# A change to a kernel

A Trainium2 kernel in raw Bass. Each change is traced through the code before it is run; then its result is given, and at the end why.

## The inputs

From the reference program:

~~~python
D_MODEL = 2048
BATCH = 1
SEQ = 256
DEPTH = 2
MEM_LEN = 256
HEAD_DIM = 128
N_MIX_HEADS = 12
N_MEM_HEADS = 4
MIX_WIDTH = N_MIX_HEADS * HEAD_DIM
MEM_WIDTH = N_MEM_HEADS * HEAD_DIM
CAT_WIDTH = MIX_WIDTH + MEM_WIDTH
Q_LORA = 512
KV_LORA = 512
QK_NOPE = 128
QK_ROPE = 64
V_HEAD = HEAD_DIM
ROPE_THETA = 10000.0
Q_BLOCK = 128
MLA_MIX_IN = Q_LORA + KV_LORA + QK_ROPE
MLA_IN = MLA_MIX_IN + MEM_WIDTH
CONV_WIDTH = 4
CHUNK = 64
GDN_MIX_IN = 4 * MIX_WIDTH + 2 * N_MIX_HEADS
GDN_IN = GDN_MIX_IN + MEM_WIDTH
D_FF = 4 * D_MODEL
ALPHA = (2 * DEPTH) ** 0.25
BETA_INIT = (8 * DEPTH) ** -0.25
N_MLA = (DEPTH + 1) // 2
N_GDN = DEPTH // 2
LN_EPS = 1e-5
RMS_EPS = 1e-6
kernel_name = "hybrid_mla_gdn_deepnorm_memory"
_drawn_inputs = setup_inputs
def setup_inputs(seed: int = 0) -> dict:
    key = jax.random.key(seed)
    ks = jax.random.split(key, 24)
    f32 = jnp.float32
    nrm = lambda k, shape, scale: jax.random.normal(k, shape, f32) * scale
    gain = lambda k, shape: 1.0 + 0.02 * jax.random.normal(k, shape, f32)
    offset = jax.random.randint(ks[2], (BATCH, 1), 0, 1024, dtype=jnp.int32)
    positions = (offset + jnp.arange(SEQ, dtype=jnp.int32)[None, :]).astype(jnp.int32)
    dt = jnp.exp(jax.random.uniform(ks[11], (N_GDN, N_MIX_HEADS), f32, np.log(1e-3), np.log(1e-1)))
    return {
        "x": jax.random.normal(ks[0], (BATCH, SEQ, D_MODEL), f32),
        "mem": jax.random.normal(ks[1], (BATCH, MEM_LEN, D_MODEL), f32),
        "positions": positions,
        "mla_w_in": nrm(ks[3], (N_MLA, D_MODEL, MLA_IN), D_MODEL ** -0.5),
        "mla_q_norm": gain(ks[4], (N_MLA, Q_LORA)),
        "mla_w_uq": nrm(ks[5], (N_MLA, Q_LORA, N_MIX_HEADS * (QK_NOPE + QK_ROPE)), Q_LORA ** -0.5),
        "mla_kv_norm": gain(ks[6], (N_MLA, KV_LORA)),
        "mla_w_ukv": nrm(ks[7], (N_MLA, KV_LORA, N_MIX_HEADS * (QK_NOPE + V_HEAD)), KV_LORA ** -0.5),
        "gdn_w_in": nrm(ks[8], (N_GDN, D_MODEL, GDN_IN), D_MODEL ** -0.5),
        "gdn_conv": nrm(ks[9], (N_GDN, CONV_WIDTH, 3 * MIX_WIDTH), CONV_WIDTH ** -0.5),
        "gdn_a_log": jnp.log(jax.random.uniform(ks[10], (N_GDN, N_MIX_HEADS), f32, 1.0, 16.0)),
        "gdn_dt_bias": dt + jnp.log(-jnp.expm1(-dt)),
        "gdn_o_norm": gain(ks[12], (N_GDN, HEAD_DIM)),
        "mem_w_kv": nrm(ks[13], (DEPTH, D_MODEL, 2 * MEM_WIDTH), D_MODEL ** -0.5),
        "w_out": nrm(ks[14], (DEPTH, CAT_WIDTH, D_MODEL), CAT_WIDTH ** -0.5 * BETA_INIT),
        "ln1_g": gain(ks[15], (DEPTH, D_MODEL)),
        "ln1_b": nrm(ks[16], (DEPTH, D_MODEL), 0.02),
        "mlp_w1": nrm(ks[17], (DEPTH, D_MODEL, D_FF), D_MODEL ** -0.5),
        "mlp_w2": nrm(ks[18], (DEPTH, D_FF, D_MODEL), D_FF ** -0.5 * BETA_INIT),
        "ln2_g": gain(ks[19], (DEPTH, D_MODEL)),
        "ln2_b": nrm(ks[20], (DEPTH, D_MODEL), 0.02),
    }
def setup_inputs(seed=0):
    import zlib
    import numpy as np
    out = dict(_drawn_inputs(seed))
    spreads = {}
    factors = {'mla_q_norm': 8.0,
     'mla_kv_norm': 8.0,
     'gdn_o_norm': 29.021,
     'mem': 3.629,
     'mem_w_kv': 3.543}
    for name, (base, spread) in spreads.items():
        noise = np.random.default_rng([zlib.crc32(name.encode()), seed]).standard_normal(out[name].shape)
        drawn = base * np.exp(spread * noise) if base else spread * noise
        out[name] = __import__('jax').numpy.asarray(drawn.astype(out[name].dtype))
    for name, factor in factors.items():
        out[name] = (out[name] * factor).astype(out[name].dtype)
    return out
~~~

## The kernel

This version passes the check below. Parts that the changes do not touch are left out, as marked.

~~~python
from contextlib import ExitStack
import numpy as np
import concourse.bass as bass
from concourse import mybir
F32 = mybir.dt.float32
F32R = mybir.dt.float32r
BF16 = mybir.dt.bfloat16
I32 = mybir.dt.int32
ACT = mybir.ActivationFunctionType
ALU = mybir.AluOpType
AX = mybir.AxisListType
P = 128
D = 2048
S = 256
TT = S // P
KT = D // P
NH = 12
NM = 4
MIXW = NH * P
LORA = 512
ROPE = 64
# ... lines 22 to 33 left out
CK = 2
CN = 512
PANEL = KT // CK
GROUPS = FF // D
UP = D // CN
GCH = 2 * UP * PANEL
# ... lines 40 to 42 left out
NC = S // CHUNK
# ... lines 44 to 49 left out
STAGES = [
    ("memk0", 1, PANEL), ("memv0", 1, PANEL), ("cq", 1, PANEL), ("ckv", 1, PANEL), ("kr", 1, 1),
    ("qm0", 1, PANEL), ("qrope", 2, 2), ("qnope", 3, 2), ("knope", 3, 2), ("v", 3, 2),
    ("out0", UP, PANEL), ("mlp0", 2 * UP * GROUPS, PANEL),
    ("memk1", 1, PANEL), ("memv1", 1, PANEL), ("ab", 1, 1),
    *[(f"{n}{g}", 1, PANEL) for g in range(HG) for n in "qkvz"],
    ("qm1", 1, PANEL), ("out1", UP, PANEL), ("mlp1", 2 * UP * GROUPS, PANEL),
# ... lines 57 to 60 left out
    at, n = {}, 0
    for name, k in stages:
        at[name] = n
        n += k
    return at, n
# ... lines 66 to 71 stand in the diff
    pass
def place(nc):
    b = Buffers()
    base = 16640
    end = 229344
    def at(name, shape, dt, offset):
        size = int(np.prod(shape[1:])) * (2 if dt == BF16 else 4)
        assert offset + size <= end, name
        buffer = nc.alloc_sbuf_tensor_at(name, shape, dt, offset=offset)
        return buffer, offset + (size + 31) // 32 * 32
    b.raw, o = at("raw", [P, NRAW, CK, CN], F32, base)
    b.whi, o = at("whi", [P, NSPLIT, CK, CN], F32R, o)
    b.wlo, o = at("wlo", [P, NSPLIT, CK, CN], F32R, o)
    x_region = o
    b.xh, o = at("xh", [P, KT, S], F32R, o)
    b.xl, o = at("xl", [P, KT, S], F32R, o)
    h_region = o
    b.hh, o = at("hh", [P, KT, S], F32R, o)
    b.hl, o = at("hl", [P, KT, S], F32R, o)
# ... lines 91 to 93 left out
    b.causal, o = at("causal", [P, TT, S], BF16, o)
# ... lines 95 to 104 left out
    b.xf, o = at("xf", [P, 2, 2 * S], F32, o)
    b.km, o = at("km", [P, NM, S], F32, o)
# ... lines 107 to 131 left out
    b.kb, o = at("kb", quad, F32, o)
# ... lines 133 to 143 left out
    b.orow = b.kb
    b.tg = b.nt
    b.aq = b.dt
    b.cv, r = at("cv", [P, GH, S], F32, h_region + 12 * S * 4)
    b.th, r = at("th", [P, GH, S], F32, h_region + KT * S * 4 + 12 * S * 4)
    b.ch, o = at("ch", [P, 8, S], F32R, stage)
# ... lines 150 to 156 stand in the diff
    b.ang, o = at("ang", [P, TT, HR], F32, o)
    b.turns, o = at("turns", [P, 2, TT, HR], F32, o)
    b.arg, o = at("arg", [P, 2, TT, HR], F32, o)
    b.trig, o = at("trig", [P, 2, TT, HR], F32, o)
# ... lines 161 to 165 left out
    b.krow, r = at("krow", [P, TT, ROPE], F32, r)
    b.krot, r = at("krot", [P, TT, 2, ROPE], F32, r)
    b.rtmp, r = at("rtmp", [P, 4, NH // 2 * HR * 2], F32, r)
    b.vrows, r = at("vrows", [P, TT, MIXW], F32, x_region)
    b.qrrow, r = at("qrrow", [P, TT, NH, ROPE], F32, r)
    b.qrt, r = at("qrt", [P, NH // 2, S], F32, r)
    b.prob, r = at("prob", [P, 2, TT, S], F32, r)
    b.probt, r = at("probt", [P, 2, 2 * S], F32, r)
    assert r <= h_region
    b.relu, o = at("relu", [P, 2, UP * S], F32, stage)
# ... lines 176 to 178 left out
class Semaphores:
    def __init__(self, signal):
# ... lines 181 to 186 left out
        self.chunk_used = signal("chunk_used")
# ... lines 188 to 203 left out
        self.z_ready = signal("z_ready")
# ... lines 205 to 217 left out
        self.c_rs = signal("c_rs")
        self.c_norm = signal("c_norm")
        self.kr_rows = signal("kr_rows")
        self.trig_set = signal("trig_set")
# ... lines 222 to 227 stand in the diff
        self.ab_rows = signal("ab_rows")
        self.g_raw = signal("g_raw")
        self.e_raw = signal("e_raw")
        self.l_raw = signal("l_raw")
# ... lines 232 to 296 left out
        self.o_lo = signal("o_lo")
        self.raw_ready = [self.raw_ready0, self.raw_ready1, self.raw_ready2, self.raw_ready3]
def build(nc, x, mem, positions_, mla_w_in, mla_q_norm, mla_w_uq, mla_kv_norm, mla_w_ukv, gdn_w_in, gdn_conv,
          gdn_a_log, gdn_dt_bias, gdn_o_norm, mem_w_kv, w_out, ln1_g, ln1_b, mlp_w1, mlp_w2, ln2_g, ln2_b, out):
    with ExitStack() as ctx:
        b = place(nc)
        sem = Semaphores(lambda name: ctx.enter_context(nc.semaphore(name)))
        panel_ps = [ctx.enter_context(nc.psum_tensor(f"panel{i}", [P, 2, 512], F32)) for i in range(2)]
        turn_ps = [ctx.enter_context(nc.psum_tensor(f"turn{i}", [P, 512], F32)) for i in range(2)]
        pt_ps = ctx.enter_context(nc.psum_tensor("pt", [P, 512], F32))
# ... lines 307 to 316 left out
        def _(sp):
            def load(c, src, off=0):
                slot = c % NRAW
                if c >= NRAW:
                    sp.wait_ge(sem.lo_ready, off + (c - NRAW + 1))
                inc = 32 // len(src)
                for dst, s in src:
                    sp.dma_start(dst(slot), s).then_inc(sem.raw_ready[slot], inc)
            def whole(w, kt, cols):
                return [(lambda slot: b.raw[:, slot],
                         w[kt * P:(kt + CK) * P, cols].rearrange("(t p) n -> p t n", p=P))]
            def panel(c0, w, n0, chunks=PANEL):
                for ci in range(chunks):
                    load(c0 + ci, whole(w, ci * CK, slice(n0, n0 + CN)))
            def heads_of(w, kt, width, h0, nh, lo, hi):
                out_ = []
                for k in range(CK):
                    src = w[(kt + k) * P:(kt + k + 1) * P, :].rearrange("p (h c) -> p h c", c=width)[:, h0:h0 + nh, lo:hi]
                    n = nh * (hi - lo)
                    out_.append((lambda slot, k=k, n=n, c=hi - lo:
# ... lines 337 to 341 left out
            def mlp(l, name):
                c0 = CHUNK_AT[name]
                with sp.Fori(0, GROUPS) as g:
                    for u in range(UP):
                        for ci in range(PANEL):
                            load(c0 + u * PANEL + ci,
                                 [(lambda slot: b.raw[:, slot],
                                   mlp_w1[l, ci * CK * P:(ci + 1) * CK * P, bass.ds(g * D + u * CN, CN)]
                                   .rearrange("(t p) n -> p t n", p=P))], g * GCH)
                    for u in range(UP):
                        for ci in range(PANEL):
                            load(c0 + (UP + u) * PANEL + ci,
                                 [(lambda slot: b.raw[:, slot],
                                   mlp_w2[l, bass.ds(g * D + ci * CK * P, CK * P), u * CN:(u + 1) * CN]
                                   .rearrange("(t p) n -> p t n", p=P))], g * GCH)
            panel(CHUNK_AT["memk0"], mem_w_kv[0], 0)
            panel(CHUNK_AT["memv0"], mem_w_kv[0], CN)
            panel(CHUNK_AT["cq"], mla_w_in[0], 0)
            panel(CHUNK_AT["ckv"], mla_w_in[0], LORA)
            load(CHUNK_AT["kr"], [(lambda slot: b.raw[:, slot].rearrange("p t (k c) -> p (t k) c", c=ROPE),
                                   mla_w_in[0, :, 2 * LORA:2 * LORA + ROPE].rearrange("(t p) n -> p t n", p=P))])
            panel(CHUNK_AT["qm0"], mla_w_in[0], 2 * LORA + ROPE)
            for name, w, width, nh, lo, hi in (("qrope", mla_w_uq, QKD, 6, P, QKD), ("qnope", mla_w_uq, QKD, 4, 0, P),
                                               ("knope", mla_w_ukv, 2 * P, 4, 0, P), ("v", mla_w_ukv, 2 * P, 4, P, 2 * P)):
# ... lines 366 to 377 stand in the diff
            panel(CHUNK_AT["memk1"], mem_w_kv[1], 0)
            panel(CHUNK_AT["memv1"], mem_w_kv[1], CN)
            load(CHUNK_AT["ab"], [(lambda slot: b.raw[:, slot].rearrange("p t (k c) -> p (t k) c", c=ROPE),
                                   gdn_w_in[0, :, GDN_AB:GDN_AB + ROPE].rearrange("(t p) n -> p t n", p=P))])
            for g in range(HG):
                for i, n in enumerate("qkvz"):
                    panel(CHUNK_AT[f"{n}{g}"], gdn_w_in[0], i * MIXW + g * CN)
            panel(CHUNK_AT["qm1"], gdn_w_in[0], GDN_QM)
            for u in range(UP):
                if u == 2:
                    sp.wait_ge(sem.o_lo, NH + 2 * NM)
                    gain_rows(ln1_g[1:2, :], ln1_b[1:2, :])
                panel(CHUNK_AT["out1"] + u * PANEL, w_out[1], u * CN)
            mlp(1, "mlp1")
            sp.wait_ge(sem.z_ready, 4)
            gain_rows(ln2_g[1:2, :], ln2_b[1:2, :])
            for j in range(4):
                for t in range(TT):
                    sp.wait_ge(sem.fin, 2 * j + t + 1)
                    c = slice(j * CN, (j + 1) * CN)
# ... lines 398 to 400 left out
        def _(pe):
            def panel_t(p, c0, chunks, ah, al, ready, off=0, poff=0, part=None):
                ps = panel_ps[p % 2]
                first, after = part or (0, chunks)
                if p >= 2 and first == 0:
                    pe.wait_ge(sem.panel_free, poff + (p - 1))
                for ci in range(first, after):
                    c = c0 + ci
                    slot = c % NSPLIT
                    pe.wait_ge(sem.lo_ready, off + (c + 1))
                    ready(ci)
                    for j in range(4):
                        o = ps[:, j // 2, (j % 2) * S:(j % 2 + 1) * S]
                        cols = slice(j * P, (j + 1) * P)
                        for k in range(CK):
                            kt = ci * CK + k
                            start = ci == 0 and k == 0 and j % 2 == 0
                            stop = ci == chunks - 1 and k == CK - 1
                            nc.tensor.matmul(o, b.whi[:, slot, k, cols], ah[:, kt, :], start=start, stop=False,
                                             skip_group_check=True)
                            nc.tensor.matmul(o, b.whi[:, slot, k, cols], al[:, kt, :], start=False, stop=False,
                                             skip_group_check=True)
# ... lines 423 to 435 stand in the diff
                    hi = b.whi[:, slot].rearrange("p t (k c) -> p (t k) c", c=CN * CK // ck)
                    lo = b.wlo[:, slot].rearrange("p t (k c) -> p (t k) c", c=CN * CK // ck)
                    for t in range(TT):
                        for k in range(ck):
                            kt = ci * ck + k
                            toks = slice(t * P, (t + 1) * P)
                            start = ci == 0 and k == 0
                            stop = ci == chunks - 1 and k == ck - 1
                            nc.tensor.matmul(ps[:, t, 0:n], ah[:, kt, toks], hi[:, k, 0:n], start=start, stop=False)
                            nc.tensor.matmul(ps[:, t, 0:n], ah[:, kt, toks], lo[:, k, 0:n], start=False, stop=False)
                            last = nc.tensor.matmul(ps[:, t, 0:n], al[:, kt, toks], hi[:, k, 0:n], start=False,
                                                    stop=stop)
                    last.then_inc(sem.chunk_used, 1)
# ... lines 449 to 457 left out
            def after_turn(name, per=CK):
                return lambda ci: pe.wait_ge(sem.turn_lo, TURN_AT[name] + (ci + 1) * per // 2)
# ... lines 460 to 466 left out
            for k in range(PANEL):
                panel_t(PANEL_AT["memk0"], CHUNK_AT["memk0"], PANEL, b.hh, b.hl, after_turn("mem0"), part=(k, k + 1))
# ... lines 469 to 486 left out
            for t in range(TT):
                last = nc.tensor.transpose(pt_ps[:, t * P:(t + 1) * P],
                                           b.krot[:, t].rearrange("p a c -> p (a c)"), b.ident[:, :])
            last.then_inc(sem.rot_t, 1)
            for i in range(2):
                panel_r(PANEL_AT["qrope"] + i, CHUNK_AT["qrope"] + 2 * i, 2, b.ch, b.cl, after_turn("cq"), n=6 * ROPE)
            for i in range(3):
                panel_t(PANEL_AT["qnope"] + i, CHUNK_AT["qnope"] + 2 * i, 2, b.ch, b.cl, after_turn("cq"))
            for i in range(3):
                panel_t(PANEL_AT["knope"] + i, CHUNK_AT["knope"] + 2 * i, 2, b.ch[:, 4:8, :], b.cl[:, 4:8, :],
                        after_turn("ckv"))
            for i in range(3):
                panel_r(PANEL_AT["v"] + i, CHUNK_AT["v"] + 2 * i, 2, b.ch[:, 4:8, :], b.cl[:, 4:8, :],
                        after_turn("ckv"))
            pe.wait_ge(sem.rot_done, 3)
            for g in range(3):
                pe.wait_ge(sem.rot_out, g + 1)
                for i in range(2):
                    for t in range(TT):
                        pair = 2 * g + i
                        last = nc.tensor.transpose(
                            pt_ps[:, (i * TT + t) * P:(i * TT + t + 1) * P],
                            b.qrrow[:, t, 2 * pair:2 * pair + 2, :].rearrange("p a c -> p (a c)"), b.ident[:, :])
                last.then_inc(sem.rot_t, 1)
            def scores(n, causal, q, k, rope):
                ps = turn_ps[n % 2]
                if n >= 2:
                    pe.wait_ge(sem.exp_done, n - 1)
                if causal:
                    nc.tensor.matmul(ps[:, :], b.identb[:, :], b.causal[:, :, :].rearrange("p t s -> p (t s)"),
                                     start=True, stop=False, skip_group_check=True)
                for t in range(TT):
                    toks = slice(t * P, (t + 1) * P)
                    nk = P * (t + 1) if causal else S
# ... lines 521 to 530 stand in the diff
            def turn_probs(n):
                pe.wait_ge(sem.norm_done, n + 1)
                if n >= 1:
                    pe.wait_ge(sem.pt_out, n)
                for i, (kb, t) in enumerate(key_blocks(n)):
                    last = nc.tensor.transpose(pt_ps[:, i * P:(i + 1) * P],
                                               b.prob[:, n % 2, t, kb * P:(kb + 1) * P], b.ident[:, :])
                last.then_inc(sem.pt_done, 1)
            def values(n, v):
                pe.wait_ge(sem.pt_out, n + 1)
                if n >= 1:
                    pe.wait_ge(sem.o_lo, n)
                blocks = key_blocks(n)
                for kb in range(TT):
                    tiles = [t for k, t in blocks if k == kb]
                    i = blocks.index((kb, tiles[0])) * P
# ... lines 547 to 557 stand in the diff
                        values(n0 + i - 3, heads[i - 3]["v"])
# ... lines 559 to 571 stand in the diff
                    turn(TURN_AT[name] + k, b.z, 2 * k)
            def mlp(l, name, turned, k0):
                p0, c0 = PANEL_AT[name], CHUNK_AT[name]
                for k in range(PANEL // 2):
                    norm_turns(turned, k0, 2 * k, 2 * k + 2)
                    panel_t(p0, c0, PANEL, b.xh, b.xl, after_turn(turned), part=(k, k + 1))
# ... lines 578 to 580 left out
            def mlp_group(l, name, turned, g, done=0):
                p0, c0 = PANEL_AT[name], CHUNK_AT[name]
                off, poff = g * GCH, g * 2 * UP
                for u in range(UP):
                    panel_t(p0 + u, c0 + u * PANEL, PANEL, b.xh, b.xl, after_turn(turned), off, poff,
                            part=(done if u == 0 else 0, PANEL))
                for u in range(UP):
                    panel_r(p0 + UP + u, c0 + (UP + u) * PANEL, PANEL, b.hh, b.hl,
                            lambda ci: pe.wait_ge(sem.hid_lo, g * UP + (GROUPS * UP * l + ci * CK // UP + 1)),
                            off=off, poff=poff)
            mlp(0, "mlp0", "ln1_0", 0)
            pe.wait_ge(sem.mem_in, 32)
            for k in range(PANEL // 2):
                for i in (2 * k, 2 * k + 1):
                    turn(TURN_AT["mem1"] + i, b.mrow, 2 * i)
                panel_t(PANEL_AT["memk1"], CHUNK_AT["memk1"], PANEL, b.hh, b.hl, after_turn("mem1"), part=(k, k + 1))
            panel_t(PANEL_AT["memk1"], CHUNK_AT["memk1"], PANEL, b.hh, b.hl, after_turn("mem1"), part=(PANEL // 2, PANEL))
            for k in range(PANEL // 2):
                panel_r(PANEL_AT["memv1"], CHUNK_AT["memv1"], PANEL, b.hh, b.hl, after_turn("mem1"), part=(k, k + 1))
                norm_turns("ln2_0", 8, 2 * k, 2 * k + 2)
            panel_r(PANEL_AT["memv1"], CHUNK_AT["memv1"], PANEL, b.hh, b.hl, after_turn("mem1"), part=(PANEL // 2, PANEL))
            panel_r(PANEL_AT["ab"], CHUNK_AT["ab"], 1, b.xh, b.xl, after_turn("ln2_0", KT), n=ROPE, ck=KT)
            side_ps = [pt_ps, o_ps]
            def conv_turns(g, i):
                p = PANEL_AT[f"q{g}"] + i
# ... lines 606 to 617 left out
            def beside(g, i0, n=1):
                for i in range(i0, i0 + n):
                    if i < PANEL:
                        panel_r(PANEL_AT[f"z{g}"], CHUNK_AT[f"z{g}"], PANEL, b.xh, b.xl, after_turn("ln2_0"),
                                part=(i, i + 1))
# ... lines 623 to 625 left out
            def gdn(g):
# ... lines 627 to 637 left out
                for t in tiles:
# ... lines 639 to 641 left out
                    each(lambda h, o, s_: nc.tensor.transpose(o, b.kb[:, t, h, :], b.ident[:, :]), side_ps[t], sem.p_kbt)
# ... lines 643 to 659 left out
                for t in tiles:
                    pe.wait_ge(sem.d_diff, n0 + t + 1)
                    each(lambda h, o, s_: nc.tensor.matmul(o, b.kt[:, t, h, :], b.kbt[:, t, h, :], start=s_, stop=True,
                                                           skip_group_check=True), side_ps[t], sem.p_l)
                for t in tiles:
                    pe.wait_ge(sem.a_qdt, n0 + t + 1)
                    each(lambda h, o, s_: nc.tensor.matmul(o, b.kt[:, t, h, :], b.qt[:, t, h, :], start=s_, stop=True,
                                                           skip_group_check=True), turn_ps[t], sem.p_aq)
# ... lines 668 to 694 left out
                for t in tiles:
                    pe.wait_ge(sem.d_xt, (g + 1) * LEVELS * TT - TT + t + 1)
                    pe.wait_ge(sem.kd_set, g + 1)
                    each(lambda h, o, s_: nc.tensor.matmul(o, b.kb[:, t, h, :], b.xt[:, t, h, :], start=s_, stop=True,
                                                           skip_group_check=True), turn_ps[t], sem.p_w)
                    each(lambda h, o, s_: nc.tensor.matmul(o, b.xt[:, t, h, :], b.vr[:, t, h, :], start=s_, stop=True,
                                                           skip_group_check=True), side_ps[t], sem.p_u)
# ... lines 702 to 704 left out
                for j in range(NC):
# ... lines 706 to 709 left out
                    if j:
                        pe.wait_ge(sem.d_s, g * (NC - 1) + j)
                        each(lambda h, o, s_: nc.tensor.matmul(o[r, :], b.wt[:, t, h, r], state[:, h, :], start=s_,
                                                               stop=True, skip_group_check=True), turn_ps[0], sem.p_vn)
# ... lines 714 to 718 left out
                    if j < NC - 1:
                        each(lambda h, o, s_: nc.tensor.matmul(o, b.kr[r, t, h, :], b.vn[r, 0, h, :], start=s_, stop=True,
                                                               skip_group_check=True), turn_ps[1], sem.p_ds)
                    each(lambda h, o, s_: nc.tensor.matmul(o[r, :], b.aq[r, t, h, r], b.vn[r, 0, h, :],
                                                           start=j == 0 and s_, stop=True, skip_group_check=True),
# ... lines 724 to 736 left out
            nc.tensor.matmul(turn_ps[0][:, 32:32 + TT * NH], b.blk[:, :], glog, start=False, stop=True,
                             skip_group_check=True)
            for j in range(NC):
                c = CHUNK * (j % 2)
                last = nc.tensor.matmul(turn_ps[1][:, j * NH:(j + 1) * NH], b.blk[:, c:c + 1].to_broadcast((P, P)),
                                        b.glog[:, j // 2, :], start=j == 0, stop=True, skip_group_check=True)
            last.then_inc(sem.p_gc, 1)
            turned_panel("q0", 2, PANEL)
            for g in range(HG):
# ... lines 746 to 748 left out
                    turned_panel(name, 3 if g and i == 1 else 0, place)
                    conv_turns(g, i - 1)
                    turned_panel(name, place, PANEL)
# ... lines 752 to 760 stand in the diff
        def _(act):
            def split(c, off=0):
                slot = c % NRAW
                uses = chunk_uses(slot, c)
                act.wait_ge(sem.raw_ready[slot], off * (32 // NRAW) + 32 * uses)
                if c >= NSPLIT:
                    act.wait_ge(sem.chunk_used, off + (c - NSPLIT + 1))
                nc.scalar.activation(b.whi[:, c % NSPLIT], b.raw[:, slot], ACT.Copy).then_inc(sem.hi_ready, 1)
            fed = [0]
            def feed(k):
                for _ in range(k):
                    if fed[0] < CHUNKS:
                        split(fed[0])
                        fed[0] += 1
            def panel_end(name, i=0, off=0):
                chunks = {n: c for n, _, c in STAGES}[name]
                c = CHUNK_AT[name] + (i + 1) * chunks
                act.wait_ge(sem.chunk_used, off + c)
            def banks(name, i=0):
                return panel_ps[(PANEL_AT[name] + i) % 2]
            def split_turn(g, dst, kt):
                act.wait_ge(sem.turn_f, g + 1)
                nc.scalar.activation(dst[:, kt:kt + 2, :].rearrange("p k s -> p (k s)"), b.xf[:, g % 2, :],
                                     ACT.Copy).then_inc(sem.turn_hi, 1)
            def take_t(name, i, dst, h0, scale):
                panel_end(name, i)
                for j in range(2):
                    last = nc.scalar.activation(dst[:, h0 + 2 * j:h0 + 2 * j + 2, :].rearrange("p k s -> p (k s)"),
                                                banks(name, i)[:, j, :], ACT.Copy, scale=scale)
# ... lines 790 to 806 left out
            for k in range(8):
                if k % 2 == 0:
                    feed(1)
                split_turn(TURN_AT["mem0"] + k, b.hh, 2 * k)
# ... lines 811 to 819 left out
            for t in range(TT):
                last = nc.scalar.activation(b.vm[:, t, :], banks("memv0")[:, t, :], ACT.Copy)
            last.then_inc(sem.panel_free, 1)
            for name, dst in (("cq", b.cqrow), ("ckv", b.ckvrow)):
                feed(PANEL)
                panel_end(name)
                for t in range(TT):
                    last = nc.scalar.activation(dst[:, t, :], banks(name)[:, t, :], ACT.Copy)
# ... lines 828 to 832 left out
            for t in range(TT):
                last = nc.scalar.activation(b.krow[:, t, :], banks("kr")[:, t, 0:ROPE], ACT.Copy)
            last.then_inc(sem.panel_free, 1)
            feed(PANEL)
            take_t("qm0", 0, b.qm, 0, scale_mem)
# ... lines 838 to 844 stand in the diff
                for t in range(TT):
                    last = nc.scalar.activation(b.qrrow[:, t, 6 * i:6 * i + 6, :].rearrange("p h c -> p (h c)"),
                                                banks("qrope", i)[:, t, 0:6 * ROPE], ACT.Copy, scale=scale_mla)
                last.then_inc(sem.panel_free, 1)
            for i in range(3):
                feed(2)
                take_t("qnope", i, b.qn, 4 * i, scale_mla)
            for i in range(3):
                feed(2)
                take_t("knope", i, b.kn, 4 * i, 1.0)
            for i in range(3):
                feed(2)
                panel_end("v", i)
                for t in range(TT):
                    last = nc.scalar.activation(b.vrows[:, t, i * CN:(i + 1) * CN], banks("v", i)[:, t, :], ACT.Copy)
                last.then_inc(sem.panel_free, 1)
            for g in range(3):
                act.wait_ge(sem.rot_t, g + 2)
                nc.scalar.activation(b.qrt[:, 2 * g:2 * g + 2, :].rearrange("p k s -> p (k s)"), pt_ps[:, :],
                                     ACT.Copy).then_inc(sem.rot_out, 1)
            def exps(n):
# ... lines 866 to 868 left out
                for t in range(TT):
                    last = nc.scalar.activation(b.prob[:, n % 2, t, :], turn_ps[n % 2][:, t * S:(t + 1) * S], ACT.Exp,
                                                bias=b.mx[:, n % 2, t:t + 1], accum_out=b.sums[:, n % 2, t:t + 1])
                last.then_inc(sem.exp_done, 1)
            def probs_out(n):
                act.wait_ge(sem.pt_done, n + 1)
                if n >= 2:
                    act.wait_ge(sem.o_done, n - 1)
                width = 2 * S if n >= NH else 2 * S - P
                nc.scalar.activation(b.probt[:, n % 2, 0:width], pt_ps[:, 0:width], ACT.Copy).then_inc(sem.pt_out, 1)
# ... lines 879 to 885 stand in the diff
                    if i < n0 + n:
# ... lines 887 to 894 stand in the diff
                    c = slice(j * CN, (j + 1) * CN)
                    nc.scalar.activation(b.z[:, t, c], b.z[:, t, c], ACT.Identity, bias=b.nmr[:, t:t + 1],
                                         scale=b.rs[:, t:t + 1]).then_inc(sem.ln_n, 1)
# ... lines 898 to 905 left out
            def mlp_group(l, name, g, last_group=False):
                c0, off = CHUNK_AT[name], g * GCH
                for u in range(2 * UP):
                    splits = PANEL - NSPLIT if last_group and u == 2 * UP - 1 else PANEL
                    for j in range(splits if u >= UP else PANEL - 1):
                        split(c0 + NSPLIT + u * PANEL + j, off)
                    if u >= UP:
                        continue
                    panel_end(name, u, off)
# ... lines 915 to 917 left out
                    for j in range(2):
                        last = nc.scalar.activation(b.relu[:, u % 2, j * CN:(j + 1) * CN], banks(name, u)[:, j, :],
                                                    ACT.Relu)
                    last.then_inc(sem.panel_free, 1)
                    split(c0 + NSPLIT + u * PANEL + PANEL - 1, off)
                    act.wait_ge(sem.sq_done, g * UP + (m + 1))
                    nc.scalar.activation(b.hh[:, 4 * u:4 * u + 4, :].rearrange("p k s -> p (k s)"),
                                         b.relu[:, u % 2, :], ACT.Copy).then_inc(sem.hid_hi, 1)
# ... lines 926 to 933 left out
            act.wait_ge(sem.chunk_used, CHUNK_AT["memk1"])
# ... lines 935 to 989 left out
            def z_rows(g):
# ... lines 991 to 996 left out
                act.wait_ge(sem.panel_free, PANEL_AT[f"z{g}"] + 1)
# ... lines 998 to 1003 left out
            def gdn(g):
# ... lines 1005 to 1036 left out
                for j in range(NC):
                    if j:
                        feed(1)
                    r = slice(CHUNK * (j % 2), CHUNK * (j % 2 + 1))
                    act.wait_ge(sem.p_o, g * NC + j + 1)
                    nc.scalar.activation(b.orow[r, j // 2].rearrange("p h c -> p (h c)"), side_ps[j // 2][r, :],
                                         ACT.Copy).then_inc(sem.a_o, 1)
                feed(1)
                for k in range(2):
                    split_turn(TURN_AT[f"gdn{g}"] + k, b.hh, g * GH + 2 * k)
            feed(PANEL)
            act.wait_ge(sem.z_ready, 3)
            for g in range(HG):
# ... lines 1050 to 1055 left out
                conv(g, 1)
                feed(PANEL // 2 + 1)
                rows_out(g, 1)
                feed(PANEL // 2 - 1)
# ... lines 1060 to 1067 stand in the diff
                norm_block(3, j)
        @block.vector
        def _(dve):
# ... lines 1071 to 1075 left out
            def split(c, off=0):
                dve.wait_ge(sem.hi_ready, off + (c + 1))
# ... lines 1078 to 1080 left out
            def feed(k):
                for _ in range(k):
                    if fed[0] < CHUNKS:
                        split(fed[0])
                        fed[0] += 1
            def turn_out(g, kt, gain=None, bias=None):
# ... lines 1087 to 1092 left out
                for i in range(2):
                    c = slice(i * S, (i + 1) * S)
# ... lines 1095 to 1142 left out
            def row_norm(i, name, row):
                dve.wait_ge(sem.panel_free, PANEL_AT[name] + 1)
# ... lines 1145 to 1172 left out
                                                   b.rinv[:, n % 2, t:t + 1], None, ALU.mult)
                last.then_inc(sem.norm_done, 1)
            def head_lo(n):
                dve.wait_ge(sem.o_hi, n + 1)
# ... lines 1177 to 1183 stand in the diff
                    if n0 <= i - 1 < n0 + n:
# ... lines 1185 to 1193 stand in the diff
                                                   ALU.add)
                last.then_inc(sem.panel_free, 1)
                dve.wait_ge(sem.panel_free, g * 2 * UP + (PANEL_AT[name] + u + 1))
                for t in range(TT):
                    nc.vector.bn_stats(b.stats[:, t, u % UP, :], b.z[:, t, c]).then_inc(sem.stats_in, 1)
            def stage_sums(panels):
                dve.wait_ge(sem.stats_in, TT * panels)
# ... lines 1201 to 1214 stand in the diff
                        feed(1)
                    turn_out(TURN_AT[name] + i, 2 * i, gain=lambda kt: vcol(0, norm_cols("g" + which, l) + kt),
                             bias=lambda kt: vcol(0, norm_cols("b" + which, l) + kt))
            def mlp_group(l, name, g, last_group=False):
                c0, off = CHUNK_AT[name], g * GCH
                for u in range(2 * UP):
                    splits = PANEL - NSPLIT if last_group and u == 2 * UP - 1 else PANEL
                    for j in range(min(splits, PANEL - 1)):
                        split(c0 + NSPLIT + u * PANEL + j, off)
                    m = UP * GROUPS * l + u
                    if u < UP:
                        dve.wait_ge(sem.panel_free, g * 2 * UP + (PANEL_AT[name] + u + 1))
                        nc.vector.tensor_tensor(b.relu[:, u % 2, :], b.relu[:, u % 2, :], b.relu[:, u % 2, :],
                                                ALU.mult).then_inc(sem.sq_done, 1)
                    else:
                        if u == UP:
                            dve.wait_ge(sem.z_ready, 2 * l + 2)
                        add_rows(name, u, g)
                    if splits == PANEL:
                        split(c0 + NSPLIT + u * PANEL + PANEL - 1, off)
# ... lines 1235 to 1252 left out
            dve.wait_ge(sem.panel_free, PANEL_AT["ab"] + 1)
# ... lines 1254 to 1274 left out
            def conv(g, i):
# ... lines 1276 to 1278 left out
                for j in range(TAPS - 1):
                    shift = TAPS - 1 - j
                    for h in range(GH):
                        blk = i * NH + g * GH + h
                        ps = panel_ps[p % 2][:, h // 2, h % 2 * S:(h % 2 + 1) * S]
# ... lines 1284 to 1296 left out
            def heads(x_):
# ... lines 1298 to 1305 left out
            def row_sums(g, i):
                dve.wait_ge(sem.panel_free, PANEL_AT["qk"[i] + str(g)] + 1)
# ... lines 1308 to 1317 left out
            def gdn(g):
                n0 = g * TT
                times(b.kb[:, :, :, :], b.kr[:, :, :, :], per_head(b.beta, g)).then_inc(sem.kb_set, 1)
                feed(4)
                dve.wait_ge(sem.panel_free, PANEL_AT[f"v{g}"] + 1)
# ... lines 1323 to 1399 left out
                nc.vector.tensor_reduce(b.ss[:, 2, :], heads(b.nt), AX.X, ALU.add).then_inc(sem.o_ss, 1)
# ... lines 1401 to 1407 left out
            dve.wait_ge(sem.z_ready, 3)
            dve.wait_ge(sem.eg_set, 1)
            for g in range(HG):
# ... lines 1411 to 1416 left out
                row_sums(g, 0)
                feed(2)
                unit_rows(g)
# ... lines 1420 to 1428 stand in the diff
                feed(1)
            norm_out("ln1_1", 1, "1")
            mlp(1, "mlp1", True)
            stage_sums(2 * (UP + UP * GROUPS))
            def finish(k):
                dve.wait_ge(sem.gb_in, 32 * k)
                for j in range(4):
                    for t in range(TT):
                        c = slice(j * CN, (j + 1) * CN)
# ... lines 1438 to 1442 left out
        def _(pool):
# ... lines 1444 to 1454 left out
            link(nc.gpsimd.memset(b.causal[:, :, :], 0.0))
            link(nc.gpsimd.affine_select(out=b.causal[:, :, :], in_=b.causal[:, :, :], compare_op=ALU.is_ge, fill=NEG,
                                         base=0, pattern=[[P, TT], [-1, S]], channel_multiplier=1))
            freq = 1.0 / (np.float32(ROPE_THETA) ** (np.arange(0, ROPE, 2, dtype=np.float32) / np.float32(ROPE)))
# ... lines 1459 to 1461 left out
            def turn_lo(g, hi, lo, kt):
# ... lines 1463 to 1469 left out
            for k in range(8):
                turn_lo(TURN_AT["mem0"] + k, b.hh, b.hl, 2 * k)
# ... lines 1472 to 1491 left out
            nc.gpsimd.tensor_scalar(b.z[:, :, :].rearrange("p t n -> p (t n)"), b.z[:, :, :].rearrange("p t n -> p (t n)"),
                                    ALPHA, None, ALU.mult).then_inc(sem.z_ready, 1)
# ... lines 1494 to 1496 left out
            def rotate(x1, x2, t, n, o1, o2):
                sin, cos = (b.trig[:, i, t, :].unsqueeze(1).to_broadcast((P, n, HR)) for i in range(2))
                tmp = [b.rtmp[:, i, 0:n * HR].rearrange("p (n c) -> p n c", c=HR) for i in range(4)]
                nc.gpsimd.tensor_tensor(tmp[0], x1, cos, ALU.mult)
                nc.gpsimd.tensor_tensor(tmp[1], x2, sin, ALU.mult)
                nc.gpsimd.tensor_tensor(tmp[2], x2, cos, ALU.mult)
# ... lines 1503 to 1508 stand in the diff
            row_rs(1)
            pool.wait_ge(sem.trig_out, 1)
            pool.wait_ge(sem.panel_free, PANEL_AT["kr"] + 1)
            for t in range(TT):
                link(rotate(b.krow[:, t, 0:HR].unsqueeze(1), b.krow[:, t, HR:ROPE].unsqueeze(1), t, 1,
                            b.krot[:, t, 0:1, 0:HR], b.krot[:, t, 0:1, HR:ROPE]))
# ... lines 1515 to 1517 left out
            pool.wait_ge(sem.panel_free, PANEL_AT["qnope"])
            for t in range(TT):
                ins = rotate(b.qrrow[:, t, :, 0:HR], b.qrrow[:, t, :, HR:ROPE], t, NH, b.qrrow[:, t, :, 0:HR],
                             b.qrrow[:, t, :, HR:ROPE])
# ... lines 1522 to 1528 left out
            def norm(k, name):
# ... lines 1530 to 1537 left out
                last.then_inc(sem.z_ready, 1)
            def mlp(l):
                with pool.Fori(0, GROUPS) as g:
                    for u in range(UP):
                        pool.wait_ge(sem.hid_hi, g * UP + (UP * GROUPS * l + u + 1))
                        nc.gpsimd.tensor_tensor(b.hl[:, 4 * u:4 * u + 4, :].rearrange("p k s -> p (k s)"),
# ... lines 1544 to 1613 left out
~~~

## The check

Each version is built for the chip and then run in the instruction-level simulator with its race detector on. The run must end, and the outputs must be finite and agree with the reference within bounds. A version can fail by a data race, a semaphore race, a deadlock, NaN or inf, wrong values, a read of memory that it has not written, or a refusal by the build. The simulator fills memory that was never written with NaN and refuses most reads of bytes that still belong to an earlier tile.

## Change 1, to the kernel above

~~~diff
--- before.py
+++ after.py
@@ -66,6 +66,10 @@
 PANEL_AT, PANELS = positions([(n, p) for n, p, _ in STAGES])
 CHUNK_AT, CHUNKS = positions([(n, p * c) for n, p, c in STAGES])
 TURN_AT, NTURNS = positions(TURNS)
+def out_chunk(name, u, ci):
+    if u < 2:
+        return CHUNK_AT[name] + 2 * ci + u
+    return CHUNK_AT[name] + u * PANEL + ci
 def chunk_uses(slot, c):
     return (c - slot) // NRAW + 1
 class Buffers:
@@ -150,7 +154,7 @@
     b.cl, o = at("cl", [P, 8, S], F32R, o)
     b.qn, o = at("qn", [P, NH, S], F32, o)
     b.kn, o = at("kn", [P, NH, S], F32, o)
-    b.krt, o = at("krt", [P, S], F32, o)
+    b.krt, o = at("krt", [P, 2, S], F32, o)
     b.invf, o = at("invf", [P, HR], F32, o)
     b.pos, o = at("pos", [P, TT], I32, o)
     b.posf, o = at("posf", [P, TT], F32, o)
@@ -222,6 +226,7 @@
         self.rot_done = signal("rot_done")
         self.rot_t = signal("rot_t")
         self.rot_out = signal("rot_out")
+        self.krt_zero = signal("krt_zero")
         self.q_rows = signal("q_rows")
         self.masks_set = signal("masks_set")
         self.gate_in = signal("gate_in")
@@ -366,12 +371,15 @@
                 for i in range(NH // nh):
                     for ci in range(2):
                         load(CHUNK_AT[name] + 2 * i + ci, heads_of(w[0], ci * CK, width, i * nh, nh, lo, hi))
-            for u in range(UP):
-                if u == 2:
+            for ci in range(PANEL):
+                for u in range(2):
+                    load(out_chunk("out0", u, ci), whole(w_out[0], ci * CK, slice(u * CN, (u + 1) * CN)))
+            for u in range(2, UP):
+                if u == 3:
                     sp.wait_ge(sem.o_lo, NH + NM)
                     gain_rows(ln1_g[0:1, :], ln1_b[0:1, :])
                     sp.dma_start(b.mrow[:, :, :], mem[0].rearrange("(t p) n -> p t n", p=P)).then_inc(sem.mem_in, 16)
-                panel(CHUNK_AT["out0"] + u * PANEL, w_out[0], u * CN)
+                panel(out_chunk("out0", u, 0), w_out[0], u * CN)
             mlp(0, "mlp0")
             sp.wait_ge(sem.z_ready, 2)
             gain_rows(ln2_g[0:1, :], ln2_b[0:1, :])
@@ -423,13 +431,13 @@
                             last = nc.tensor.matmul(o, b.wlo[:, slot, k, cols], ah[:, kt, :], start=False,
                                                     stop=stop, skip_group_check=True)
                     last.then_inc(sem.chunk_used, 1)
-            def panel_r(p, c0, chunks, ah, al, ready, n=CN, ck=CK, off=0, poff=0, part=None):
+            def panel_r(p, c0, chunks, ah, al, ready, n=CN, ck=CK, off=0, poff=0, part=None, at=None):
                 ps = panel_ps[p % 2]
                 first, after = part or (0, chunks)
                 if p >= 2 and first == 0:
                     pe.wait_ge(sem.panel_free, poff + (p - 1))
                 for ci in range(first, after):
-                    c = c0 + ci
+                    c = at(ci) if at else c0 + ci
                     slot = c % NSPLIT
                     pe.wait_ge(sem.lo_ready, off + (c + 1))
                     ready(ci)
@@ -521,10 +529,9 @@
                     last = nc.tensor.matmul(ps[:, t * S:t * S + nk], q[:, toks], k[:, 0:nk], start=not causal and t == 0,
                                             stop=not rope, skip_group_check=True)
                     if rope:
-                        lo, pair = rope
-                        last = nc.tensor.matmul(ps[:, t * S:t * S + nk], b.qrt[lo:lo + ROPE, pair, toks],
-                                                b.krt[lo:lo + ROPE, 0:nk], start=False, stop=True,
-                                                skip_group_check=True)
+                        half, pair = rope
+                        last = nc.tensor.matmul(ps[:, t * S:t * S + nk], b.qrt[:, pair, toks], b.krt[:, half, 0:nk],
+                                                start=False, stop=True, skip_group_check=True)
                 last.then_inc(sem.scored, 1)
             def key_blocks(n):
                 return [(kb, t) for kb in range(TT) for t in range(TT) if n >= NH or t >= kb]
@@ -547,11 +554,12 @@
                     last = nc.tensor.matmul(o_ps[:, tiles[0] * P:S], v(kb), b.probt[:, n % 2, i:i + len(tiles) * P],
                                             start=kb == 0, stop=kb == TT - 1, skip_group_check=True)
                 last.then_inc(sem.o_done, 1)
-            def attention(n0, heads):
+            def attention(n0, heads, between):
                 n = len(heads)
                 for i in range(n + 3):
                     if i < n:
                         scores(n0 + i, heads[i]["causal"], heads[i]["q"], heads[i]["k"], heads[i]["rope"])
+                    between(i)
                     if 2 <= i < n + 2:
                         turn_probs(n0 + i - 2)
                     if i >= 3:
@@ -559,13 +567,22 @@
             pe.wait_ge(sem.rot_out, 4)
             pe.wait_ge(sem.const_set, 2)
             pe.wait_ge(sem.panel_free, PANEL_AT["out0"])
+            def out0_chunk(j):
+                u, ci = j % 2, j // 2
+                panel_r(PANEL_AT["out0"] + u, None, PANEL, b.hh, b.hl, lambda ci: pe.wait_ge(sem.o_lo, 2 * ci + 2),
+                        part=(ci, ci + 1), at=lambda ci: out_chunk("out0", u, ci))
+            def out1_chunk(ci):
+                panel_r(PANEL_AT["out1"], CHUNK_AT["out1"], PANEL, b.hh, b.hl,
+                        lambda ci: pe.wait_ge(sem.o_lo, NH + NM + max(0, 2 * ci + 2 - NH)), part=(ci, ci + 1))
             mem_heads = [dict(causal=False, q=b.qm[:, h, :], k=b.km[:, h, :], rope=None,
                               v=lambda kb, h=h: b.vm[:, kb, h * P:(h + 1) * P]) for h in range(NM)]
-            attention(0, [dict(causal=True, q=b.qn[:, h, :], k=b.kn[:, h, :], rope=(ROPE * (h % 2), h // 2),
-                               v=lambda kb, h=h: b.vrows[:, kb, h * P:(h + 1) * P]) for h in range(NH)] + mem_heads)
-            pe.wait_ge(sem.o_lo, NH + NM)
-            for u in range(UP):
-                panel_r(PANEL_AT["out0"] + u, CHUNK_AT["out0"] + u * PANEL, PANEL, b.hh, b.hl, lambda ci: None)
+            attention(0, [dict(causal=True, q=b.qn[:, h, :], k=b.kn[:, h, :], rope=(h % 2, h // 2),
+                               v=lambda kb, h=h: b.vrows[:, kb, h * P:(h + 1) * P]) for h in range(NH)] + mem_heads,
+                      lambda i: out0_chunk(i - 5) if i >= 5 else None)
+            for j in range(NH + NM - 2, 2 * PANEL):
+                out0_chunk(j)
+            for u in range(2, UP):
+                panel_r(PANEL_AT["out0"] + u, out_chunk("out0", u, 0), PANEL, b.hh, b.hl, lambda ci: None)
             def norm_turns(name, k0, first, after):
                 for k in range(first, after):
                     pe.wait_ge(sem.ln_n, k0 + 2 * (k // 2) + 2)
@@ -752,9 +769,10 @@
                 gdn(g)
             pe.wait_ge(sem.turn_lo, TURN_AT["ln1_1"])
             pe.wait_ge(sem.panel_free, PANEL_AT["out1"])
-            attention(NH + NM, mem_heads)
-            pe.wait_ge(sem.o_lo, NH + 2 * NM)
-            for u in range(UP):
+            attention(NH + NM, mem_heads, lambda i: out1_chunk(i) if i < NH // CK else None)
+            for ci in range(NH // CK, PANEL):
+                out1_chunk(ci)
+            for u in range(1, UP):
                 panel_r(PANEL_AT["out1"] + u, CHUNK_AT["out1"] + u * PANEL, PANEL, b.hh, b.hl, lambda ci: None)
             mlp(1, "mlp1", "ln1_1", 16)
         @block.scalar
@@ -838,7 +856,11 @@
             for k in range(2):
                 split_turn(TURN_AT["ckv"] + k, b.ch, 4 + 2 * k)
             act.wait_ge(sem.rot_t, 1)
-            nc.scalar.activation(b.krt[:, :], pt_ps[:, 0:S], ACT.Copy).then_inc(sem.rot_out, 1)
+            act.wait_ge(sem.krt_zero, 1)
+            for i in range(2):
+                r = slice(i * ROPE, (i + 1) * ROPE)
+                last = nc.scalar.activation(b.krt[r, i, :], pt_ps[r, 0:S], ACT.Copy)
+            last.then_inc(sem.rot_out, 1)
             for i in range(2):
                 feed(2)
                 panel_end("qrope", i)
@@ -879,7 +901,7 @@
             def head_hi(n):
                 act.wait_ge(sem.o_done, n + 1)
                 nc.scalar.activation(b.hh[:, n if n < KT else n - NM, :], o_ps[:, 0:S], ACT.Copy).then_inc(sem.o_hi, 1)
-            def attention(n0, n):
+            def attention(n0, n, fed_from, fed_steps):
                 for i in range(n0, n0 + n + 3):
                     if n0 <= i - 2 < n0 + n:
                         probs_out(i - 2)
@@ -887,8 +909,10 @@
                         exps(i)
                     if i - 3 >= n0:
                         head_hi(i - 3)
-            attention(0, NH + NM)
-            feed(UP * PANEL)
+                    if fed_from <= i - n0 < fed_from + fed_steps:
+                        feed(1)
+            attention(0, NH + NM, 5, NH + NM - 2)
+            feed(UP * PANEL - (NH + NM - 2))
             def norm_block(k, j):
                 act.wait_ge(sem.ln_rs, k + 1)
                 for t in range(TT):
@@ -1060,8 +1084,8 @@
                 conv(g, 2)
                 gdn(g)
             take_t("qm1", 0, b.qm, 0, scale_mem)
-            attention(NH + NM, NM)
-            feed(UP * PANEL)
+            attention(NH + NM, NM, 0, NH // CK)
+            feed(UP * PANEL - NH // CK)
             norm(2, "ln1_1")
             mlp(1, "mlp1", True)
             for j in range(4):
@@ -1177,7 +1201,7 @@
                 kt = n if n < KT else n - NM
                 nc.vector.tensor_tensor(b.hl[:, kt, :], o_ps[:, 0:S], b.hh[:, kt, :].bitcast(F32),
                                         ALU.subtract).then_inc(sem.o_lo, 1)
-            def attention(n0, n):
+            def attention(n0, n, fed_from, fed_steps):
                 for i in range(n0, n0 + n + 3):
                     if i < n0 + n:
                         maxima(i)
@@ -1185,9 +1209,14 @@
                         divide(i - 1)
                     if i - 3 >= n0:
                         head_lo(i - 3)
+                    if fed_from <= i - n0 < fed_from + fed_steps:
+                        feed(1)
             def add_rows(name, u, g=0):
                 chunks = {n: c for n, _, c in STAGES}[name]
-                dve.wait_ge(sem.chunk_used, g * GCH + (CHUNK_AT[name] + (u + 1) * chunks))
+                if name == "out0":
+                    dve.wait_ge(sem.chunk_used, out_chunk(name, u, PANEL - 1) + 1)
+                else:
+                    dve.wait_ge(sem.chunk_used, g * GCH + (CHUNK_AT[name] + (u + 1) * chunks))
                 c = slice(u % UP * CN, (u % UP + 1) * CN)
                 for t in range(TT):
                     last = nc.vector.tensor_tensor(b.z[:, t, c], panel_ps[(PANEL_AT[name] + u) % 2][:, t, :], b.z[:, t, c],
@@ -1201,14 +1230,14 @@
                 for t in range(TT):
                     last = nc.vector.bn_aggr(b.mv[:, t, :], b.stats[:, t, :, :].rearrange("p a c -> p (a c)"))
                 last.then_inc(sem.ln_mv, 1)
-            attention(0, NH + NM)
+            attention(0, NH + NM, 5, NH + NM - 2)
             dve.wait_ge(sem.z_ready, 1)
             for u in range(UP):
-                feed(PANEL - 1)
+                feed(1 if u == 0 else 0 if u == 1 else PANEL - 1)
                 add_rows("out0", u)
                 if u == UP - 1:
                     stage_sums(UP)
-                feed(1)
+                feed(0 if u == 1 else 1)
             def norm_out(name, l, which, splits=False):
                 for i in range(8):
                     if splits and i % 2 == 0:
@@ -1420,9 +1449,9 @@
                 feed(2)
                 conv(g, 2)
                 gdn(g)
-            attention(NH + NM, NM)
+            attention(NH + NM, NM, 0, NH // CK)
             for u in range(UP):
-                feed(PANEL - 1)
+                feed(PANEL - 1 - (NH // CK if u == 0 else 0))
                 add_rows("out1", u)
                 if u == UP - 1:
                     stage_sums(2 * UP + UP * GROUPS)
@@ -1503,6 +1532,8 @@
                 link(nc.gpsimd.tensor_tensor(tmp[3], x1, sin, ALU.mult))
                 nc.gpsimd.tensor_tensor(o1, tmp[0], tmp[1], ALU.subtract)
                 return nc.gpsimd.tensor_tensor(o2, tmp[2], tmp[3], ALU.add)
+            pool.wait_ge(sem.z_ready, 1)
+            nc.gpsimd.memset(b.krt[:, :, :], 0.0).then_inc(sem.krt_zero, 1)
             row_rs(0)
             for k in range(2):
                 turn_lo(TURN_AT["cq"] + k, b.ch, b.cl, 2 * k)
~~~

### Trace

1. Hunks in order.
- `out_chunk`: indices of out0 chunks, u=0 and u=1 interleaved.
- `krt`: `[P, S]` becomes `[P, 2, S]`, 1 KiB more per partition.
- New semaphore `krt_zero`.
- SP: out0 load order; the gain/`mrow` loads move from u=2 to u=3.
- PE: `panel_r` gains `at`; the rope matmul uses all 128 rows; `attention` gains `between`; out0 and out1 chunks are issued inside it.
- ACT: `krt` written in two halves; `attention` feeds splits.
- DVE: `attention` feeds; `add_rows` waits on a new count for out0; the remaining feeds are reduced.
- Pool: a wait on `z_ready` and a memset of `krt`.

2. `krt` contents. The transpose of `b.krot[:, t]`, shape `[P, 2*ROPE]`, puts copy 0 on partitions 0–63 and copy 1 on 64–127 of `pt_ps`. ACT writes `krt[0:64, 0]` and `krt[64:128, 1]`, same partitions in and out. The memset supplies zeros for the other halves. `qrt[:, pair]` holds head 2·pair on rows 0–63 and head 2·pair+1 on rows 64–127. For h=5, `rope=(1, 2)`: rows 0–63 multiply zeros and rows 64–127 multiply the key. The sum equals the former K=64 product, and `qrt` is finite on all rows because the Copy writes all of them. Operands are fp32 from SBUF starting at partition 0, with the output in PSUM.

3. Who orders the memset against PE? Pool increments `krt_zero`; ACT waits on it before its copies; the second copy increments `rot_out`; PE waits for `rot_out` 4 before scores. ACT is strict FIFO by the Trainium skill's PSUM page, so the increment on `last` follows the first half. `pool.wait_ge(sem.z_ready, 1)` is met by Pool's own earlier `.then_inc(sem.z_ready, 1)`, so it cannot hang. Could the memset, earlier than the old ACT write, hit a live alias? From `stage`, `ch`, `cl`, `qn`, `kn` take 8+8+12+12 KiB, so `krt` starts 40 KiB in. `relu` covers only the first 8 KiB. The left-out placements at 176–178 cannot be settled; nothing printed overlaps early.

4. Chunk numbering, with PANEL=8. SP loads ci outer, u inner: out0+0, +1, … +15, then +16..+23 and +24..+31. PE's `out0_chunk(j)` uses u=j%2, ci=j//2, so chunk out0+j. j=0, 7, 15 give (0,0), (1,3), (1,7), matching the columns and rows loaded. Consumption is consecutive, so `chunk_used` keeps meaning "first c chunks used", and ring slots stay in order.

5. PSUM for two open panels. u=0 and u=1 use the two different `panel_ps` tensors, and each `ps[:, t]` is its own bank. `start` occurs only at ci=0, k=0 per bank, so no `first_mm` clears another open group; the skill's PSUM page limits clearing to that bank. Attention uses `turn_ps`, `pt_ps`, `o_ps`. `panel_free` is at PANEL_AT["out0"] before attention, covering p-1 for both u=0 and u=1.

6. Data readiness. `out0_chunk(j)` reads kt=2ci, 2ci+1 after `o_lo >= 2*ci+2`. First trip, i=5, j=0: needs 2; values(0), values(1) were issued at steps 3 and 4. Middle, i=11, j=6, ci=3: needs 8, head 7, whose values was at step 10. Last, i=18, j=13, ci=6: needs 14, and values(13) was at step 16. j=14 and 15 need 16. `o_lo` follows `o_hi` through DVE's wait, so `hh` is covered; later head writes touch other kt.

7. Can the feeds deadlock? At step i PE runs `between(i)` before `values(i-3)`, while DVE feeds after `head_lo(i-3)`, which needs that values. If DVE had fed nothing ahead, PE would wait for its own later instruction. The lead must be found. Old code did `feed(PANEL - 1)` and then waited for all 8 chunks, so the lead A is at least 1. `mlp_group` starts at `c0 + NSPLIT`, with 32 feeds per out stage; `norm_out("ln1_1", 1, "1")` has no splits, so A=NSPLIT at out1. For out0 A is at least 1, from the add wait.

8. Running it with A≥1. At step i DVE has fed A+(i-5) chunks, so chunk i-5 is ready when A≥1: it was fed at step i-1 or earlier. At step i ACT splits out0+A+(i-5) and waits for `chunk_used` of that index minus NSPLIT plus 1. With A=NSPLIT that is out0+i-4, exactly the chunk PE issues in `between(i)`, before anything else ACT needs at that step. DVE's `hi_ready` follows from ACT's feed. PE's turn_probs(i-2) needs divide(i-2), at DVE step i-1 ahead of that step's feed. No cycle.

9. SP side. Before its `o_lo` 16 wait at u=3 it has issued 24 chunks. ACT needs at most A+14 during attention. For the later feeds, `o_lo` 16 comes from attention's last step, where no feed at u=3 is required. It closes.

10. Feed totals for out0. ACT: 14+18=32. DVE: 14, then 1/add/1, 0/add/0, 7/add/1, 7/add/1, giving 32. u=0's add waits out0+15; DVE has fed A+15. u=1 waits 16; fed A+16. u=2 waits 24; fed A+23, enough for A≥1. u=3 waits 32; fed A+31. PE u=2 waits `panel_free` p0+1, given by u=0's add.

11. out1. Chunks 0..5 run at i=0..5 and read kt 0..11, the GDN heads, covered by `turn_lo` at TURN_AT["ln1_1"] and `o_lo` 16. ci=6 waits 18 and ci=7 waits 20; mem heads 16..19 land in kt 12..15. ACT at step i waits for chunk_used out1+i+1, issued in `between(i)`. Feeds: ACT 6+26=32; DVE 6+1+1+24=32, with the u=0 add at A+7≥8.

12. Removed waits. `o_lo` NH+NM before the out0 loop is replaced by the j=14 wait; NH+2·NM before out1 by ci=7. The moved gain and `mrow` loads keep `o_lo` 16, and the first consumers come after out0. `mrow` still lands only after attention.

13. Weighing. No certain fault appears. The riskiest new access is PE's chunk inside attention, ahead of `values`; the split lead and `o_lo >= 2*ci+2` close it. What remains is the hidden layout around `krt` (1 KiB growth and an earlier write). The forecast is a pass.

Verdict before the run: it passes the check (chance of passing: 83 in 100).

### Result

The version passed the check. It also gave the right result on a Trainium2 chip.

## Why change 1 passed

A near version deadlocked:

~~~text
DeadlockException: Deadlock detected!
simulate(): machine quiescent with 65 timeline(s) still parked — deadlock:
  core 0 I-14540: parked on SemWait { wait: SyncWait { sync_type: semaphore, id: 120, ant_name: Some("turn_f"), wait_mode: sem_ge_imm, wait_value: Some(21), wait_reg: None }, receive_overhead_ns: 8 }
  core 0 I-16982: parked on SemWait { wait: SyncWait { sync_type: semaphore, id: 104, ant_name: Some("hi_ready"), wait_mode: sem_ge_imm, wait_value: Some(100), wait_reg: None }, receive_overhead_ns: 7 }
[cut]
~~~

From that version to this one:

~~~diff
--- before.py
+++ after.py
@@ -1238,5 +1238,5 @@
                 if u == UP - 1:
                     stage_sums(UP)
-                feed(1)
+                feed(0 if u == 1 else 1)
             def norm_out(name, l, which, splits=False):
                 for i in range(8):
~~~

The weak place is the split count on VectorE in the out0 stage. Attention now feeds 14 chunks, so the row-add loop must feed only 18 more. With `feed(1 if u == 0 else 0 if u == 1 else PANEL - 1)` and `feed(0 if u == 1 else 1)` the trips give 2, 0, 8, 8: 14+18=32. ScalarE feeds 14 plus `feed(UP * PANEL - (NH + NM - 2))`, also 32.

The near version ended each trip in `feed(1)`, so u=1 fed one chunk more and VectorE reached 33. Its `split` waits for `hi_ready` at `off + (c + 1)`; the message shows a wait for 100, so c=99. By `STAGES`, out0 covers chunks 63 to 94 and mlp0 starts at 95. Both MLP loops start at `c0 + NSPLIT`; 99 fits that index if NSPLIT is 4, which is left out.

ScalarE has stopped feeding and is parked on `turn_f` 21, likely the first ln1_0 turn. VectorE makes that turn only in `norm_out`, after the surplus split. Each waits for the other. The message names the two waits; attributing them to ScalarE and VectorE is likely, from the code. The rule comes from the code: before it gives what the producer waits for, the consumer of one split stream must not feed more chunks than the producer has fed ahead of that wait.

The trace in hindsight. The forecast was right. Step 10 decided it: ACT 14+18 and DVE 14+2+0+8+8, both 32, with each add's wait inside what has been fed. That is the count the near version broke.

Step 8 is false in "before anything else ACT needs at that step": PE issues `scores(...)` ahead of `between(i)`, and ACT's `exps(i)` uses those scores. The order still has no cycle, since ACT's `feed(1)` comes last in its step.

Step 3 left open the placements it could not see, and step 13 repeated that doubt; the simulator pass and the correct chip run show no fault there in the runs made. Steps 7 and 8 took the lead A from the later loops, since NSPLIT and the first feeds are left out; the message's 100 fits a lead of 4.

To carry over. When feeds of a shared chunk stream are moved into another loop, add up the feeds of both the producer and the consumer engine over the whole stage, trip by trip: one surplus on the consumer can block it ahead of work the producer awaits.
